# A change to a kernel

A Trainium2 kernel in Tile for eight cores. Each change is traced through the code before it is run; then its result is given, and at the end why.

## The inputs

From the reference program:

~~~python
D_MODEL = 1024
BATCH = 1
SEQ = 512
DEPTH = 2
D_MIX = D_MODEL
CA = D_MIX // 2
A_GROUPS = 8
CONV_WIDTH = 31
CB = D_MIX // 2
GB = 4
DB = CB // GB
CHUNK = 128
N_HEADS = 16
HEAD_DIM = D_MIX // N_HEADS
Q_BLOCK = 128
D_FF = 2816
N_EVEN = (DEPTH + 1) // 2
N_ODD = DEPTH // 2
EPS = 1e-6
kernel_name = "hybrid_conv_gmlp_stickbreaking_macaron"
_drawn_inputs = setup_float32
def setup_float32(seed: int = 0) -> dict:
    key = jax.random.key(0)
    ks = iter(jax.random.split(key, 32))
    f32 = jnp.float32
    def nrm(shape, fan_in):
        return jax.random.normal(next(ks), shape, f32) * (fan_in ** -0.5)
    def gain(shape):
        return 1.0 + 0.02 * jax.random.normal(next(ks), shape, f32)
    def bias(shape, s=0.02):
        return s * jax.random.normal(next(ks), shape, f32)
    return {
        "x": jax.random.normal(next(ks), (BATCH, SEQ, D_MODEL), f32),
        "g_ffn1": gain((DEPTH, D_MODEL)),
        "w_ffn1_gate": nrm((DEPTH, D_MODEL, D_FF), D_MODEL),
        "w_ffn1_up": nrm((DEPTH, D_MODEL, D_FF), D_MODEL),
        "w_ffn1_down": nrm((DEPTH, D_FF, D_MODEL), D_FF),
        "g_mix": gain((DEPTH, D_MODEL)),
        "w_in_ab": nrm((N_EVEN, D_MODEL, 2 * CA + 2 * CB), D_MODEL),
        "conv_w": nrm((N_EVEN, CONV_WIDTH, CA), CONV_WIDTH),
        "conv_b": bias((N_EVEN, CA)),
        "ln_a_g": gain((N_EVEN, CA)),
        "ln_a_b": bias((N_EVEN, CA)),
        "ln_v_g": gain((N_EVEN, GB, DB)),
        "ln_v_b": bias((N_EVEN, GB, DB)),
        "sp_w": nrm((N_EVEN, GB, CHUNK, CHUNK), CHUNK),
        "sp_b": 1.0 + bias((N_EVEN, GB, CHUNK), 0.1),
        "w_out_ab": nrm((N_EVEN, CA + CB, D_MODEL), CA + CB),
        "w_qkv": nrm((N_ODD, D_MODEL, 3 * D_MIX), D_MODEL),
        "w_o": nrm((N_ODD, D_MIX, D_MODEL), D_MIX),
        "g_ffn2": gain((DEPTH, D_MODEL)),
        "w_ffn2_gate": nrm((DEPTH, D_MODEL, D_FF), D_MODEL),
        "w_ffn2_up": nrm((DEPTH, D_MODEL, D_FF), D_MODEL),
        "w_ffn2_down": nrm((DEPTH, D_FF, D_MODEL), D_FF),
        "g_final": gain((D_MODEL,)),
    }
def setup_float32(seed=0):
    import zlib
    import numpy as np
    out = dict(_drawn_inputs(seed))
    spreads = {}
    factors = {'g_ffn1': 4.817,
     'g_mix': 2.753,
     'conv_b': 3.974,
     'ln_a_g': 7.214,
     'ln_a_b': 7.502,
     'ln_v_g': 7.275,
     'ln_v_b': 7.749,
     'g_ffn2': 6.987,
     'g_final': 2.824}
    for name, (base, spread) in spreads.items():
        noise = np.random.default_rng([zlib.crc32(name.encode()), seed]).standard_normal(out[name].shape)
        drawn = base * np.exp(spread * noise) if base else spread * noise
        out[name] = __import__('jax').numpy.asarray(drawn.astype(out[name].dtype))
    for name, factor in factors.items():
        out[name] = (out[name] * factor).astype(out[name].dtype)
    return out
def setup_inputs():
    return {k: jnp.asarray(v).astype(jnp.bfloat16) for k, v in setup_float32(0).items()}
~~~

## The kernel

This version passes the check below.

~~~python
from concourse import mybir
import concourse.bass as bass
from concourse.masks import make_identity
G = [list(range(8))]
BF = mybir.dt.bfloat16
F32 = mybir.dt.float32
ACT = mybir.ActivationFunctionType
ALU = mybir.AluOpType
AX = mybir.AxisListType
EPS = 1e-6
ALL8 = ("core_a", "core_b", "hbm")
def input_shard_spec():
    spec = {}
    for n in ("ffn1", "ffn2"):
        spec[f"w_{n}_gate"] = (None, None, ALL8)
        spec[f"w_{n}_up"] = (None, None, ALL8)
        spec[f"w_{n}_down"] = (None, ALL8, None)
    spec["conv_w"] = (None, None, ALL8)
    spec["conv_b"] = (None, ALL8)
    spec["ln_a_g"] = (None, ALL8)
    spec["ln_a_b"] = (None, ALL8)
    spec["ln_v_g"] = (None, ("core_a", "core_b"), "hbm")
    spec["ln_v_b"] = (None, ("core_a", "core_b"), "hbm")
    spec["sp_w"] = (None, ("core_a", "core_b"), None, None)
    spec["sp_b"] = (None, ("core_a", "core_b"), None)
    spec["w_o"] = (None, ALL8, None)
    return spec
def kernel(tc, ins, outs):
    nc = tc.nc
    out = outs[0]
    from contextlib import ExitStack
    ctx = ExitStack()
    with ctx:
        const = ctx.enter_context(tc.sbuf_pool(name="const", bufs=1))
        wp = ctx.enter_context(tc.sbuf_pool(name="wp", bufs=1))
        hp = ctx.enter_context(tc.sbuf_pool(name="hp", bufs=2))
        work = ctx.enter_context(tc.sbuf_pool(name="work", bufs=2))
        psm = ctx.enter_context(tc.psum_pool(name="psm", bufs=6))
        pst = ctx.enter_context(tc.psum_pool(name="pst", bufs=2))
        pid = nc.sync.partition_id()
        E_ = mybir.EngineType
        ctx.enter_context(tc.manual_schedule(engines={E_.PE, E_.Activation, E_.DVE, E_.Pool, E_.SP}))
        W = {}
        flat = {}
        queue = []
        def later(o, i):
            queue.append((o, i))
        def ffn_weights(n, l):
            t = wp.tile([128, 8704], BF, name=f"w_{n}_{l}")
            flat[n, l] = t
            g = t[:, 0:2816].rearrange("p (k f) -> p k f", k=8)
            u = t[:, 2816:5632].rearrange("p (k f) -> p k f", k=8)
            d = t[:, 5632:8704].rearrange("p (k f) -> p k f", k=3)
            W[n, l] = (g, u, d)
            gs = ins[f"w_{n}_gate"][l].rearrange("(k p) f -> p k f", p=128)
            us = ins[f"w_{n}_up"][l].rearrange("(k p) f -> p k f", p=128)
            ds_ = ins[f"w_{n}_down"][l]
            for q in range(2):
                later(g[:, 4 * q:4 * q + 4], gs[:, 4 * q:4 * q + 4])
                later(u[:, 4 * q:4 * q + 4], us[:, 4 * q:4 * q + 4])
            for q in range(3):
                w = min(128, 352 - 128 * q)
                later(d[0:w, q], ds_[128 * q:128 * q + w])
        def issue(n=1, after=None):
            for _ in range(min(n, len(queue))):
                o, i = queue.pop(0)
                dma = nc.sync.dma_start(out=o, in_=i)
                if after is not None:
                    tc.add_manual_dep(dma.ins, after.ins.name, mybir.DependencyInfo(mybir.DependencyClass.Sync, mybir.DependencyReason.DATA), reason="pace loads")
        warm = const.tile([128, 1], F32, name="warm")
        nc.vector.memset(warm[:], 0.0)
        nc.scalar.activation(warm[:], warm[:], ACT.Silu)
        vrowa = const.tile([16, 128], BF, name="vrowa")
        nc.scalar.dma_start(out=vrowa[:], in_=ins["g_ffn1"][:, :].rearrange("l (k p) -> (l k) p", p=128))
        xt = [const.tile([128, 1024], BF, name=f"xt{i}") for i in range(4)]
        def load_x(i):
            nc.sync.dma_start(out=xt[i][:], in_=ins["x"][0, i * 128:(i + 1) * 128, :])
        load_x(0)
        load_x(1)
        ffn_weights("ffn1", 0)
        issue(4)
        load_x(2)
        load_x(3)
        issue(3)
        xrow = const.tile([64, 1024], BF, name="xrow")
        for c in range(2):
            nc.sync.dma_start(out=xrow[32 * c:32 * c + 32], in_=ins["x"][0, bass.ds(pid * 32 + 256 * c, 32), :])
        vrow = const.tile([64, 128], BF, name="vrow")
        nc.vector.memset(vrow[:], 0.0)
        nc.sync.dma_start(out=vrow[0:16], in_=ins["g_mix"][:, :].rearrange("l (k p) -> (l k) p", p=128))
        nc.sync.dma_start(out=vrow[16:32], in_=ins["g_ffn2"][:, :].rearrange("l (k p) -> (l k) p", p=128))
        nc.sync.dma_start(out=vrow[32:40], in_=ins["g_final"][:].rearrange("(k p) -> k p", p=128))
        nc.sync.dma_start(out=vrow[41:42, 0:64], in_=ins["ln_a_g"][:, :])
        nc.sync.dma_start(out=vrow[42:43, 0:64], in_=ins["ln_a_b"][:, :])
        nc.sync.dma_start(out=vrow[48:63, :], in_=ins["conv_w"][0, 0:30, :].rearrange("(k j) c -> k (j c)", j=2))
        nc.sync.dma_start(out=vrow[63:64, 0:64], in_=ins["conv_w"][0, 30:31, :])
        cbrow = const.tile([1, 64], BF, name="cbrow")
        nc.sync.dma_start(out=cbrow[:], in_=ins["conv_b"][:, :])
        spw = const.tile([128, 128], BF, name="spw")
        nc.sync.dma_start(out=spw[:], in_=ins["sp_w"][0, 0])
        spb = const.tile([1, 128], BF, name="spb")
        nc.sync.dma_start(out=spb[:], in_=ins["sp_b"][0])
        lvg = const.tile([128, 64], BF, name="lvg")
        lvb = const.tile([128, 64], BF, name="lvb")
        nc.sync.dma_start(out=lvg[:], in_=ins["ln_v_g"][0].to_broadcast([128, 64]))
        nc.sync.dma_start(out=lvb[:], in_=ins["ln_v_b"][0].to_broadcast([128, 64]))
        win = wp.tile([128, 8, 320], BF, name="win")
        wi = ins["w_in_ab"][0].rearrange("(k p) f -> p k f", p=128)
        sib = nc.s_assert_within(pid + 1 - (pid % 2) * 2, 0, 7)
        for j, off in enumerate((pid * 64, pid * 64 + 512, pid * 64 + 1024, pid * 64 + 1536, sib * 64 + 1536)):
            later(win[:, :, 64 * j:64 * j + 64], wi[:, :, bass.ds(off, 64)])
        wout = wp.tile([128, 1024], BF, name="wout")
        for j in range(2):
            later(wout[64 * j:64 * j + 64], ins["w_out_ab"][0, bass.ds(pid * 64 + 512 * j, 64), :])
        ffn_weights("ffn2", 0)
        ffn_weights("ffn1", 1)
        wqkv = wp.tile([128, 8, 384], BF, name="wqkv")
        wq = ins["w_qkv"][0].rearrange("(k p) f -> p k f", p=128)
        for j in range(3):
            later(wqkv[:, :, 128 * j:128 * j + 128], wq[:, :, bass.ds(pid * 128 + 1024 * j, 128)])
        wo = wp.tile([128, 1024], BF, name="wo")
        later(wo[:], ins["w_o"][0])
        ffn_weights("ffn2", 1)
        ones = const.tile([128, 128], BF, name="ones")
        nc.vector.memset(ones[:], 1.0)
        ident = const.tile([128, 128], BF, name="ident")
        make_identity(nc, ident[:])
        mhalf = const.tile([128, 2], F32, name="mhalf")
        nc.vector.memset(mhalf[:], -0.5)
        onesd = const.tile([128, 128], BF, name="onesd")
        nc.vector.memset(onesd[:], 1.0 / 1024.0)
        nones = const.tile([128, 128], BF, name="nones")
        nc.vector.memset(nones[:], -1.0)
        negm = const.tile([128, 128], BF, name="negm")
        nc.vector.memset(negm[:], 0.0)
        ntri = const.tile([128, 128], BF, name="ntri")
        identf = const.tile([32, 32], F32, name="identf")
        nc.vector.tensor_copy(out=identf[:], in_=ident[0:32, 0:32])
        apad = const.tile([128, 544], BF, name="apad")
        wps_ = psm.tile([128, 128], F32, name="mm", tag="mm")
        for i in range(22):
            nc.tensor.matmul(wps_[:], ones[:], ones[:], start=True, stop=True)
        veca = const.tile([128, 16], F32, name="veca")
        vps = pst.tile([128, 16], BF, name="st", tag="st")
        nc.tensor.transpose(vps[:], vrowa[:], ident[0:16, 0:16])
        nc.vector.tensor_copy(out=veca[:], in_=vps[:])
        for i in range(12):
            nc.tensor.matmul(wps_[:], ones[:], ones[:], start=True, stop=True)
        vec = const.tile([128, 64], F32, name="vec")
        gcol = {("ffn1", 0): veca[:, 0:8], ("ffn1", 1): veca[:, 8:16], ("mix", 0): vec[:, 0:8], ("mix", 1): vec[:, 8:16],
                ("ffn2", 0): vec[:, 16:24], ("ffn2", 1): vec[:, 24:32], "final": vec[:, 32:40]}
        lag, lab = vec[0:64, 41:42], vec[0:64, 42:43]
        dconv = const.tile([128, 16, 64], BF, name="dconv")
        wsT = const.tile([128, 128], BF, name="wsT")
        hT = [None, None]
        def first_norm(c):
            h = [hp.tile([128, 8, 4, 32], BF, name=f"h{c}{q}", tag=f"h{c}{q}") for q in range(2)]
            hT[c] = (h, None)
            dgs = []
            for j in range(2):
                x = xt[2 * c + j]
                rs = work.tile([128, 1], F32, name="rs0")
                if c == 0:
                    sq = work.tile([128, 1024], BF, name="sqx", bufs=1)
                    ss = work.tile([128, 1], F32, name="ss0")
                    nc.scalar.activation(sq[:], x[:], ACT.Square, accum_out=ss[:])
                    nc.vector.tensor_scalar(out=rs[:], in0=ss[:], scalar1=1.0 / 1024.0, scalar2=EPS, op0=ALU.mult, op1=ALU.add)
                else:
                    bst = work.tile([128, 2, 6], F32, name="bst0")
                    for i in range(2):
                        nc.vector.bn_stats(out=bst[:, i, :], in_=x[:, 512 * i:512 * i + 512])
                    mv = work.tile([128, 2], F32, name="bmv0")
                    nc.vector.bn_aggr(out=mv[:], in_=bst[:])
                    m2 = work.tile([128, 1], F32, name="m20")
                    nc.vector.scalar_tensor_tensor(out=m2[:], in0=mv[:, 0:1], scalar=mv[:, 0:1], in1=mv[:, 1:2], op0=ALU.mult, op1=ALU.add)
                    nc.vector.tensor_scalar_add(out=rs[:], in0=m2[:], scalar1=EPS)
                nc.gpsimd.tensor_tensor(out=rs[:], in0=rs[:], in1=mhalf[:, 0:1], op=ALU.pow)
                dgs.append(rs)
            yield
            g = gcol["ffn1", 0]
            for j in range(2):
                x = xt[2 * c + j]
                dg = work.tile([128, 128], BF, name="dg")
                nc.vector.tensor_scalar_mul(out=dg[:], in0=ident[:], scalar1=dgs[j][:])
                for q in range(2):
                    tp = psm.tile([128, 4, 128], F32, name="mm", tag="mm")
                    for k in range(4):
                        kk = 4 * q + k
                        nc.tensor.matmul(tp[:, k, :], x[:, kk * 128:(kk + 1) * 128], dg[:], start=(k == 0), stop=(k == 3), skip_group_check=True)
                    if q == 0:
                        nc.vector.tensor_tensor(out=h[q][:, 4 * j:4 * j + 4], in0=tp[:].rearrange("p k (r t) -> p r k t", t=32),
                                                in1=g[:, 0:4].unsqueeze(1).unsqueeze(3).to_broadcast([128, 4, 4, 32]), op=ALU.mult)
                    else:
                        for k in range(4):
                            nc.scalar.activation(h[q][:, 4 * j:4 * j + 4, k, :], tp[:, k, :].rearrange("p (r t) -> p r t", t=32), ACT.Copy, scale=g[:, 4 + k:5 + k])
                if j == 0:
                    yield
            yield
        xo = [const.tile([128, 8, 32], F32, name=f"xo{c}") for c in range(2)]
        def own_x():
            xps = psm.tile([128, 8, 64], BF, name="mm", tag="mm")
            for k in range(8):
                nc.tensor.transpose(xps[:, k, :], xrow[:, k * 128:(k + 1) * 128], ident[0:64, 0:64])
            for c in range(2):
                nc.vector.tensor_copy(out=xo[c][:], in_=xps[:, :, 32 * c:32 * c + 32])
        def more_constants():
            nc.gpsimd.memset(apad[:], 0.0)
            vps = pst.tile([128, 64], BF, name="st", tag="st")
            nc.tensor.transpose(vps[:], vrow[:], ident[0:64, 0:64])
            nc.vector.tensor_copy(out=vec[:], in_=vps[:])
            id2 = const.tile([128, 64], F32, name="id2")
            nc.vector.tensor_add(out=id2[:], in0=ident[:, 0:64], in1=ident[:, 64:128])
            nc.vector.tensor_scalar_mul(out=id2[:], in0=id2[:], scalar1=0.5)
            nc.gpsimd.tensor_tensor(out=dconv[:], in0=id2[:].unsqueeze(1).to_broadcast([128, 16, 64]),
                                    in1=vec[:, 48:64].unsqueeze(2).to_broadcast([128, 16, 64]), op=ALU.mult)
            wps = pst.tile([128, 128], BF, name="st", tag="st")
            nc.tensor.transpose(wps[:], spw[:], ident[:])
            nc.vector.tensor_copy(out=wsT[:], in_=wps[:])
            nc.gpsimd.affine_select(out=wsT[:], in_=wsT[:], compare_op=ALU.is_ge, fill=0.0, base=0,
                                    pattern=[[1, 128]], channel_multiplier=-1)
            nc.gpsimd.affine_select(out=ntri[:], in_=nones[:], compare_op=ALU.is_ge, fill=0.0, base=0,
                                    pattern=[[-1, 128]], channel_multiplier=1)
            nc.gpsimd.affine_select(out=negm[:], in_=negm[:], compare_op=ALU.is_gt, fill=-30000.0, base=0,
                                    pattern=[[1, 128]], channel_multiplier=-1)
        ownr = [None, None]
        def preload(func):
            nc.scalar.activation(warm[:], warm[:], func)
        def rhs_of(h, k):
            return h[k // 4][:, :, k % 4, :]
        def norm_steps(c, stage_recv, scale, gkey, own_r, on_pe):
            x = xo[c]
            g = gcol[gkey]
            final = gkey == "final"
            sqs = []
            state = {}
            if final:
                rows = pst.tile([32, 1024], BF, name="st", tag="st")
            else:
                h = [hp.tile([128, 8, 4, 32], BF, name=f"h{c}{q}", tag=f"h{c}{q}") for q in range(2)]
                r = hp.tile([128, 8, 32], F32, name=f"r{c}", tag=f"r{c}")
            def piece(q):
                xq = x[:, 4 * q:4 * q + 4, :]
                if on_pe:
                    ps = psm.tile([128, 128], F32, name="mm", tag="mm")
                    for R in range(8):
                        nc.tensor.matmul(ps[:], ident[:], stage_recv[q][:, R, :], start=(R == 0), stop=(R == 7))
                    red = ps[:].rearrange("p (m t) -> p m t", t=32)
                else:
                    rt = work.tile([128, 4, 32], F32, name=f"red{c}")
                    nc.vector.tensor_reduce(out=rt[:].rearrange("p m t -> p (m t)"), in_=stage_recv[q][:].rearrange("p r f -> p f r"), axis=AX.X, op=ALU.add)
                    red = rt[:]
                if own_r is None:
                    nc.vector.scalar_tensor_tensor(out=xq, in0=red, scalar=scale, in1=xq, op0=ALU.mult, op1=ALU.add)
                else:
                    rr = work.tile([128, 4, 32], F32, name=f"rr{c}")
                    nc.vector.scalar_tensor_tensor(out=rr[:], in0=red, scalar=scale, in1=own_r.unsqueeze(1).to_broadcast([128, 4, 32]), op0=ALU.mult, op1=ALU.mult)
                    nc.vector.tensor_tensor(out=xq, in0=rr[:], in1=xq, op=ALU.add)
                xg = work.tile([128, 4, 32], BF, name=f"xg{c}")
                nc.vector.tensor_tensor(out=xg[:], in0=xq, in1=g[:, 4 * q:4 * q + 4].unsqueeze(2).to_broadcast([128, 4, 32]), op=ALU.mult)
                sq = work.tile([128, 4, 32], BF, name=f"sq{c}")
                nc.scalar.activation(sq[:], xq, ACT.Square)
                sqs.append(sq)
                if final:
                    for k in range(4):
                        nc.tensor.transpose(rows[:, (4 * q + k) * 128:(4 * q + k + 1) * 128], xg[:, k, :], ident[:])
                    return
                with tc.collective(replica_groups=G, shared_outs=[h[q][:]], sems=1, stream=f"ag{c}{q}") as cc:
                    inc = cc.remote_dma_broadcast_einops(h[q][:].rearrange("p r m t -> p r (m t)"), xg[:].rearrange("p m t -> p (m t)"),
                                                         remote_sem=cc.sems[0], repeat="R P F -> S P R F")
                    cc.wait_inc(cc.sems[0], inc, acquire=[h[q][:]])
            def stats():
                sps = pst.tile([32, 1], F32, name="st", tag="st")
                for k in range(8):
                    nc.tensor.matmul(sps[:], sqs[k // 4][:, k % 4, :], onesd[:, 0:1], start=(k == 0), stop=(k == 7))
                ms = work.tile([32, 1], F32, name=f"ms{c}")
                nc.vector.tensor_scalar_add(out=ms[:], in0=sps[:], scalar1=EPS)
                nc.gpsimd.tensor_tensor(out=ms[:], in0=ms[:], in1=mhalf[0:32, 0:1], op=ALU.pow)
                state["ms"] = ms
            def gather_rms():
                rps = pst.tile([128, 32], F32, name="st", tag="st")
                nc.tensor.matmul(rps[:], state["ms"][:].to_broadcast([32, 128]), identf[:], start=True, stop=True)
                rs = hp.tile([128, 32], F32, name=f"rsend{c}", tag=f"rsend{c}")
                nc.scalar.copy(out=rs[:], in_=rps[:])
                with tc.collective(replica_groups=G, shared_outs=[r[:]], sems=1, stream=f"rms{c}") as cc:
                    inc = cc.remote_dma_broadcast_einops(r[:], rs[:], remote_sem=cc.sems[0], repeat="R P F -> S P R F")
                    cc.wait_inc(cc.sems[0], inc, acquire=[r[:]])
                hT[c] = (h, r[:].rearrange("p r t -> p (r t)"))
                ownr[c] = rs[:]
            def gather_rows():
                y = work.tile([32, 1024], BF, name=f"y{c}")
                nc.scalar.activation(y[:, 0:512], rows[:, 0:512], ACT.Copy, scale=state["ms"][:])
                nc.vector.tensor_scalar_mul(out=y[:, 512:1024], in0=rows[:, 512:1024], scalar1=state["ms"][:])
                every = flat[("ffn1", "ffn2")[c], 0][0:32, 0:8192].rearrange("p (r f) -> p r f", r=8)
                with tc.collective(replica_groups=G, shared_outs=[every], sems=1, stream=f"fin{c}") as cc:
                    inc = cc.remote_dma_broadcast_einops(every, y[:], remote_sem=cc.sems[0], repeat="R P F -> S P R F")
                    cc.wait_inc(cc.sems[0], inc, acquire=[every])
                nc.sync.dma_start(out=out[0, 256 * c:256 * c + 256, :].rearrange("(r p) f -> p r f", p=32), in_=every)
            return [lambda: piece(0), lambda: piece(1), stats, gather_rows if final else gather_rms]
        def project_out(c, lhs, rhs, nk, recvs, dve=False):
            for q in range(2):
                stage = hp.tile([128, 8, 4, 32], BF, name=f"stage{c}{q}", tag=f"stage{c}{q}", bufs=1)
                for m2 in range(2):
                    ps = psm.tile([128, 2, 256], F32, name="mm", tag="mm")
                    for k in range(nk):
                        for mm in range(2):
                            m = 4 * q + 2 * m2 + mm
                            last = nc.tensor.matmul(ps[:, mm, :], lhs(k, m), rhs(k), start=(k == 0 and mm == 0), stop=(k == nk - 1), skip_group_check=True)
                    o = stage[:, :, 2 * m2:2 * m2 + 2, :].rearrange("p s m t -> p m s t")
                    i = ps[:].rearrange("p m (s t) -> p m s t", t=32)
                    if dve and m2 == 1:
                        nc.vector.tensor_copy(out=o, in_=i)
                    else:
                        nc.scalar.copy(out=o, in_=i)
                    if m2 == 0:
                        yield last
                recv = hp.tile([128, 8, 128], BF, name=f"recv{c}{q}", tag=f"recv{c}{q}", bufs=1)
                with tc.collective(replica_groups=G, shared_outs=[recv[:]], sems=1, stream=f"rs{c}{q}") as cc:
                    inc = cc.remote_dma_broadcast_einops(recv[:], stage[:].rearrange("p s m t -> p s (m t)"), remote_sem=cc.sems[0], rearrange="R P S F -> S P R F")
                    cc.wait_inc(cc.sems[0], inc, acquire=[recv[:]])
                recvs.append(recv)
                yield last
        def ffn(c, key, recvs):
            wg, wu, wd = W[key]
            acts = [None] * 3
            pss = {}
            sgs = {}
            def width(m):
                return 128 if m < 2 else 96
            for kind, m in (("g", 0), ("g", 1), ("u", 0), ("g", 2), ("u", 1), ("u", 2)):
                h, r = hT[c]
                mw = width(m)
                w = wg if kind == "g" else wu
                ps = psm.tile([128, 256], F32, name="mm", tag="mm")
                for k in range(8):
                    last = nc.tensor.matmul(ps[0:mw], w[:, k, m * 128:m * 128 + mw], rhs_of(h, k), start=(k == 0), stop=(k == 7))
                if kind == "g":
                    sg = work.tile([128, 256], F32, name=f"sg{c}{m}", bufs=1)
                    if r is None:
                        nc.scalar.activation(sg[0:mw], ps[0:mw], ACT.Silu)
                    else:
                        gn = work.tile([128, 256], F32, name="gn")
                        nc.vector.tensor_tensor(out=gn[0:mw], in0=ps[0:mw], in1=r[0:mw], op=ALU.mult)
                        nc.scalar.activation(sg[0:mw], gn[0:mw], ACT.Silu)
                    sgs[m] = sg
                else:
                    a = work.tile([128, 256], BF, name=f"act{c}{m}", bufs=1)
                    nc.vector.tensor_tensor(out=a[0:mw], in0=sgs[m][0:mw], in1=ps[0:mw], op=ALU.mult)
                    acts[m] = a
                yield last
            yield from project_out(c, lambda k, m: wd[0:width(k), k, m * 128:(m + 1) * 128], lambda k: acts[k][0:width(k)], 3, recvs)
        def token_major(ps, r, c):
            sb = work.tile([128, 256], BF, name=f"tmaj{c}")
            nc.vector.tensor_tensor(out=sb[:], in0=ps[:], in1=r, op=ALU.mult)
            tp = pst.tile([128, 2, 128], BF, name="st", tag="st")
            for j in range(2):
                nc.tensor.transpose(tp[:, j, :], sb[:, j * 128:(j + 1) * 128], ident[:])
            return tp
        def project_in(w, h):
            ps = psm.tile([128, 256], F32, name="mm", tag="mm")
            mw = w.shape[2]
            for k in range(8):
                last = nc.tensor.matmul(ps[0:mw], w[:, k, :], rhs_of(h, k), start=(k == 0), stop=(k == 7))
            return ps, last
        def conv_mixer(c, recvs):
            h, r = hT[c]
            c0 = 30 + 256 * c
            vg, last = project_in(win[:, :, 0:128], h)
            gn = work.tile([64, 256], F32, name="gnc")
            nc.vector.scalar_tensor_tensor(out=gn[:], in0=vg[64:128, :], scalar=0.5, in1=r[64:128], op0=ALU.mult, op1=ALU.mult)
            th = work.tile([64, 256], F32, name="th")
            nc.scalar.activation(th[:], gn[:], ACT.Tanh)
            val = work.tile([64, 256], F32, name="val")
            nc.vector.tensor_tensor(out=val[:], in0=vg[0:64, :], in1=r[0:64], op=ALU.mult)
            yield last
            vps, last = project_in(win[:, :, 192:320], h)
            nc.vector.scalar_tensor_tensor(out=apad[0:64, c0:c0 + 256], in0=th[:], scalar=1.0, in1=val[:], op0=ALU.add, op1=ALU.mult)
            nc.vector.scalar_tensor_tensor(out=apad[64:128, c0 - 1:c0 + 255], in0=th[:], scalar=1.0, in1=val[:], op0=ALU.add, op1=ALU.mult)
            sb = work.tile([128, 256], BF, name="tmaj")
            nc.vector.tensor_tensor(out=sb[:], in0=vps[:], in1=r, op=ALU.mult)
            yield last
            ups = psm.tile([128, 256], F32, name="mm", tag="mm")
            for k in range(8):
                last = nc.tensor.matmul(ups[64:128, :], win[:, k, 128:192], rhs_of(h, k), start=(k == 0), stop=(k == 7))
            us = work.tile([128, 256], F32, name="us")
            nc.vector.tensor_tensor(out=us[64:128], in0=ups[64:128], in1=r[64:128], op=ALU.mult)
            yield last
            y = psm.tile([128, 2, 64], F32, name="mm", tag="mm")
            for j in range(2):
                for kk in range(16):
                    t0 = 2 * kk + 256 * c + 128 * j
                    nc.tensor.matmul(y[:, j, :], apad[:, t0:t0 + 128], dconv[:, kk, :], start=(j == 0 and kk == 0), stop=False, skip_group_check=True)
                last = nc.tensor.matmul(y[:, j, :], ones[0:1, :], cbrow[:], start=False, stop=True, skip_group_check=True)
            sts = work.tile([128, 2, 6], F32, name="sts")
            for j in range(2):
                nc.vector.bn_stats(out=sts[:, j, :], in_=y[:, j, :])
            stg = hp.tile([128, 8, 2, 6], F32, name=f"stg{c}", tag=f"stg{c}")
            with tc.collective(replica_groups=G, shared_outs=[stg[:]], sems=1, stream=f"st{c}") as cc:
                inc = cc.remote_dma_broadcast_einops(stg[:].rearrange("p r j s -> p r (j s)"), sts[:].rearrange("p j s -> p (j s)"), remote_sem=cc.sems[0], repeat="R P F -> S P R F")
                cc.wait_inc(cc.sems[0], inc, acquire=[stg[:]])
            yield last
            tp = pst.tile([128, 2, 128], BF, name="st", tag="st")
            for j in range(2):
                nc.tensor.transpose(tp[:, j, :], sb[:, j * 128:(j + 1) * 128], ident[:])
            st = work.tile([128, 2, 6], F32, name="bst")
            mv = work.tile([128, 2, 2], F32, name="bmv")
            for j in range(2):
                nc.vector.bn_stats(out=st[:, j], in_=tp[:, j, :])
            for j in range(2):
                nc.vector.bn_aggr(out=mv[:, j], in_=st[:, j])
            vr = work.tile([128, 2], F32, name="vr")
            nc.vector.tensor_scalar_add(out=vr[:], in0=mv[:, :, 1], scalar1=EPS)
            nc.gpsimd.tensor_tensor(out=vr[:], in0=vr[:], in1=mhalf[:], op=ALU.pow)
            vb = work.tile([128, 2, 64], BF, name="vbf")
            for j in range(2):
                vn = work.tile([128, 64], F32, name=f"vn{j}")
                nc.vector.scalar_tensor_tensor(out=vn[:], in0=tp[:, j, 0:64], scalar=mv[:, j, 0:1], in1=lvg[:], op0=ALU.subtract, op1=ALU.mult)
                nc.vector.scalar_tensor_tensor(out=vb[:, j], in0=vn[:], scalar=vr[:, j:j + 1], in1=lvb[:], op0=ALU.mult, op1=ALU.add)
            yield last
            spp = psm.tile([128, 256], F32, name="mm", tag="mm")
            for j in range(2):
                nc.tensor.matmul(spp[64:128, j * 128:(j + 1) * 128], vb[:, j], wsT[:], start=(j == 0), stop=False, skip_group_check=True)
                last = nc.tensor.matmul(spp[64:128, j * 128:(j + 1) * 128], ones[0:1, 0:64], spb[:], start=False, stop=True, skip_group_check=True)
            ab = work.tile([128, 256], BF, name=f"ab{c}", bufs=1)
            nc.vector.tensor_tensor(out=ab[64:128], in0=us[64:128], in1=spp[64:128], op=ALU.mult)
            yield last
            mva = work.tile([128, 2, 2], F32, name="mva")
            for j in range(2):
                nc.vector.bn_aggr(out=mva[:, j], in_=stg[:, :, j, :])
            rn = work.tile([128, 2], F32, name="rn")
            nc.vector.tensor_scalar_add(out=rn[:], in0=mva[:, :, 1], scalar1=EPS)
            nc.gpsimd.tensor_tensor(out=rn[:], in0=rn[:], in1=mhalf[:], op=ALU.pow)
            an = work.tile([128, 2, 64], BF, name="an")
            for j in range(2):
                nc.vector.tensor_scalar(out=an[:, j], in0=y[:, j, :], scalar1=mva[:, j, 0:1], scalar2=rn[:, j:j + 1], op0=ALU.subtract, op1=ALU.mult)
            at = pst.tile([64, 2, 128], BF, name="st", tag="st")
            for j in range(2):
                last = nc.tensor.transpose(at[:, j, :], an[:, j], ident[:])
            nc.scalar.activation(ab[0:64], at[:].rearrange("p j t -> p (j t)"), ACT.Silu, bias=lab, scale=lag)
            yield last
            yield from project_out(c, lambda k, m: wout[:, m * 128:(m + 1) * 128], lambda k: ab[:], 1, recvs, dve=True)
        kT = const.tile([128, 512], BF, name="kT")
        vS = const.tile([128, 4, 128], BF, name="vS")
        def attention(c, recvs):
            h, r = hT[c]
            ps, last = project_in(wqkv[:, :, 128:256], h)
            nc.vector.tensor_tensor(out=kT[:, 256 * c:256 * c + 256], in0=ps[:], in1=r, op=ALU.mult)
            yield last
            qT = work.tile([128, 256], BF, name="qT")
            ps, last = project_in(wqkv[:, :, 0:128], h)
            nc.vector.scalar_tensor_tensor(out=qT[:], in0=ps[:], scalar=0.125, in1=r, op0=ALU.mult, op1=ALU.mult)
            yield last
            ps, last = project_in(wqkv[:, :, 256:384], h)
            sb = work.tile([128, 256], BF, name="tmaj")
            nc.vector.tensor_tensor(out=sb[:], in0=ps[:], in1=r, op=ALU.mult)
            yield last
            nb = 2 * c + 2
            lo = [128 if i == nb - 1 else 0 for i in range(nb)]
            sp = {}
            aa = {}
            def logits(hd, i2):
                p0 = 64 * hd
                t = psm.tile([128, 2, 256], F32, name="mm", tag="mm")
                for i in (2 * i2, 2 * i2 + 1):
                    zz = t[:, i % 2, :]
                    nc.tensor.matmul(zz[:, lo[i]:256], kT[p0:p0 + 64, i * 128:(i + 1) * 128], qT[p0:p0 + 64, lo[i]:256],
                                     start=(i % 2 == 0), stop=False, skip_group_check=True)
                    if i >= nb - 2:
                        d0 = 0 if i == nb - 2 else 128
                        nc.tensor.matmul(zz[:, d0:d0 + 128], ident[:], negm[:], start=False, stop=False, skip_group_check=True)
                return t
            for hd in range(2):
                for i2 in reversed(range(nb // 2)):
                    t = logits(hd, i2)
                    s = work.tile([128, 2, 256], BF, name=f"sp{hd}{i2}", bufs=1)
                    for i in (2 * i2 + 1, 2 * i2):
                        if i == nb - 1 or i == nb - 2:
                            nc.scalar.activation(s[:, i % 2, lo[i]:256], t[:, i % 2, lo[i]:256], ACT.Softplus)
                        sp[i, hd] = s[:, i % 2, :]
                    if i2 != nb // 2 - 1:
                        nc.scalar.activation(s[:], t[:], ACT.Softplus)
                if hd == 0:
                    tp = pst.tile([128, 2, 128], BF, name="st", tag="st")
                    for j in range(2):
                        nc.tensor.transpose(tp[:, j, :], sb[:, j * 128:(j + 1) * 128], ident[:])
                    nc.vector.tensor_copy(out=vS[:, 2 * c:2 * c + 2, :], in_=tp[:])
                else:
                    preload(ACT.Exp)
                yield last
            for hd in range(2):
                for i2 in reversed(range(nb // 2)):
                    t = logits(hd, i2)
                    a = work.tile([128, 2, 256], BF, name=f"at{hd}{i2}", bufs=1)
                    for i in (2 * i2 + 1, 2 * i2):
                        for j in range(i, nb):
                            last = nc.tensor.matmul(t[:, i % 2, lo[j]:256], (ntri if j == i else nones)[:], sp[j, hd][:, lo[j]:256],
                                                    start=False, stop=(j == nb - 1), skip_group_check=True)
                        if i == nb - 1 or i == nb - 2:
                            nc.scalar.activation(a[:, i % 2, lo[i]:256], t[:, i % 2, lo[i]:256], ACT.Exp)
                        aa[i, hd] = a[:, i % 2, :]
                    if i2 != nb // 2 - 1:
                        nc.scalar.activation(a[:], t[:], ACT.Exp)
                if hd == 1:
                    preload(ACT.Softplus if c == 0 else ACT.Silu)
                yield last
            ops_ = psm.tile([128, 256], F32, name="mm", tag="mm")
            for hd in range(2):
                p0 = 64 * hd
                for i in range(nb):
                    last = nc.tensor.matmul(ops_[p0:p0 + 64, lo[i]:256], vS[:, i, p0:p0 + 64], aa[i, hd][:, lo[i]:256], start=(i == 0), stop=(i == nb - 1), skip_group_check=True)
            oT = work.tile([128, 256], BF, name="oT")
            nc.vector.tensor_copy(out=oT[:], in_=ops_[:])
            yield last
            yield from project_out(c, lambda k, m: wo[:, m * 128:(m + 1) * 128], lambda k: oT[:], 1, recvs, dve=True)
        stages = [
            (lambda c, rv: ffn(c, ("ffn1", 0), rv), 0.5, ("mix", 0)),
            (conv_mixer, 1.0, ("ffn2", 0)),
            (lambda c, rv: ffn(c, ("ffn2", 0), rv), 0.5, ("ffn1", 1)),
            (lambda c, rv: ffn(c, ("ffn1", 1), rv), 0.5, ("mix", 1)),
            (attention, 1.0, ("ffn2", 1)),
            (lambda c, rv: ffn(c, ("ffn2", 1), rv), 0.5, "final"),
        ]
        steps = [None, None]
        norms = [[], []]
        lastmm = [None]
        def half(c):
            for st, (fn, scale, gkey) in enumerate(stages):
                recvs = []
                own = None
                it = fn(c, recvs)
                for last in it:
                    if own is None and st in (0, 2, 3, 5):
                        own = ownr[c]
                    if len(recvs) == 2:
                        norms[c].extend(norm_steps(c, recvs, scale, gkey, own, (st, c) in ((0, 1), (1, 0), (3, 1), (4, 0), (5, 1))))
                    lastmm[0] = last
                    yield
        steps = [half(0), half(1)]
        def run(script):
            for ch in script:
                if ch in "AB":
                    next(steps["AB".index(ch)])
                elif ch in "ab":
                    norms["ab".index(ch)].pop(0)()
                elif ch == "L":
                    issue(1, lastmm[0])
        prep = first_norm(0)
        for _ in prep:
            pass
        prep = first_norm(1)
        run("A")
        next(prep)
        run("AAAL")
        next(prep)
        run("AAL")
        next(prep)
        run("AL")
        own_x()
        run("AL")
        more_constants()
        run("ALA")
        run("aBLBaBLBLBaLBaBLBBLB")
        ffn_a = "bALAbALAAbAALbALAA"
        ffn_b = ffn_a.replace("A", "B").replace("b", "a")
        run("AbAbALbALbBBABALBAALAAABBaBBaBBBaa")
        run(ffn_a)
        run(ffn_b)
        run(ffn_a)
        run(ffn_b)
        preload(ACT.Softplus)
        run("AbAbAbAAbBBAABAAAAABBaaBBaaBBBBB")
        run(ffn_a)
        run(ffn_b)
        run("bbbb")
~~~

## The check

Each version is built for the chip and then run in the instruction-level simulator with its race detector on. The run must end, and the outputs must be finite and agree with the reference within bounds. A version can fail by a data race, a semaphore race, a deadlock, NaN or inf, wrong values, a read of memory that it has not written, or a refusal by the build. The simulator fills memory that was never written with NaN and refuses most reads of bytes that still belong to an earlier tile. Tile gives a tile its slot at its first write; tiles of one tag take their slots in the order in which the code first writes them, while other ready work may be reordered; a deadlock over slots is found when the kernel is built. The race detector takes semaphore waits and drains, with what follows from them, as order. Queue order serves between TensorE's matmuls and transposes, except in the row-tile case below; on another engine it does not order a compute instruction's write after an earlier compute instruction's read, whatever the distance. It also counts as data races, when nothing orders them, two engines on one PSUM bank and 32-partition quadrant, reads included; two matmuls from different row tiles of one tiling mode into one bank and quadrant; and two Pool instructions in which different Q7 cores both read or both write the same 16 partitions, the cores being counted from each operand's start partition. A wait on an engine's compute instruction covers its earlier compute instructions. Most reads of SBUF or PSUM bytes last written under another tensor's name are refused, padding included.

## Change 1, to the kernel above

~~~diff
--- before.py
+++ after.py
@@ -117,7 +117,8 @@
         wqkv = wp.tile([128, 8, 384], BF, name="wqkv")
         wq = ins["w_qkv"][0].rearrange("(k p) f -> p k f", p=128)
         for j in range(3):
-            later(wqkv[:, :, 128 * j:128 * j + 128], wq[:, :, bass.ds(pid * 128 + 1024 * j, 128)])
+            for q in range(2):
+                later(wqkv[:, 4 * q:4 * q + 4, 128 * j:128 * j + 128], wq[:, 4 * q:4 * q + 4, bass.ds(pid * 128 + 1024 * j, 128)])
         wo = wp.tile([128, 1024], BF, name="wo")
         later(wo[:], ins["w_o"][0])
         ffn_weights("ffn2", 1)
@@ -234,7 +235,7 @@
             sqs = []
             state = {}
             if final:
-                rows = pst.tile([32, 1024], BF, name="st", tag="st")
+                xgs = []
             else:
                 h = [hp.tile([128, 8, 4, 32], BF, name=f"h{c}{q}", tag=f"h{c}{q}") for q in range(2)]
                 r = hp.tile([128, 8, 32], F32, name=f"r{c}", tag=f"r{c}")
@@ -258,11 +259,13 @@
                 xg = work.tile([128, 4, 32], BF, name=f"xg{c}")
                 nc.vector.tensor_tensor(out=xg[:], in0=xq, in1=g[:, 4 * q:4 * q + 4].unsqueeze(2).to_broadcast([128, 4, 32]), op=ALU.mult)
                 sq = work.tile([128, 4, 32], BF, name=f"sq{c}")
-                nc.scalar.activation(sq[:], xq, ACT.Square)
+                if on_pe:
+                    nc.vector.tensor_tensor(out=sq[:], in0=xq, in1=xq, op=ALU.mult)
+                else:
+                    nc.scalar.activation(sq[:], xq, ACT.Square)
                 sqs.append(sq)
                 if final:
-                    for k in range(4):
-                        nc.tensor.transpose(rows[:, (4 * q + k) * 128:(4 * q + k + 1) * 128], xg[:, k, :], ident[:])
+                    xgs.append(xg)
                     return
                 with tc.collective(replica_groups=G, shared_outs=[h[q][:]], sems=1, stream=f"ag{c}{q}") as cc:
                     inc = cc.remote_dma_broadcast_einops(h[q][:].rearrange("p r m t -> p r (m t)"), xg[:].rearrange("p m t -> p (m t)"),
@@ -276,11 +279,20 @@
                 nc.vector.tensor_scalar_add(out=ms[:], in0=sps[:], scalar1=EPS)
                 nc.gpsimd.tensor_tensor(out=ms[:], in0=ms[:], in1=mhalf[0:32, 0:1], op=ALU.pow)
                 state["ms"] = ms
+                if final:
+                    for q in range(2):
+                        rows = psm.tile([32, 512], BF, name="mm", tag="mm")
+                        for k in range(4):
+                            nc.tensor.transpose(rows[:, k * 128:(k + 1) * 128], xgs[q][:, k, :], ident[:])
+                        state[q] = rows
             def gather_rms():
                 rps = pst.tile([128, 32], F32, name="st", tag="st")
                 nc.tensor.matmul(rps[:], state["ms"][:].to_broadcast([32, 128]), identf[:], start=True, stop=True)
                 rs = hp.tile([128, 32], F32, name=f"rsend{c}", tag=f"rsend{c}")
-                nc.scalar.copy(out=rs[:], in_=rps[:])
+                if on_pe:
+                    nc.vector.tensor_copy(out=rs[:], in_=rps[:])
+                else:
+                    nc.scalar.copy(out=rs[:], in_=rps[:])
                 with tc.collective(replica_groups=G, shared_outs=[r[:]], sems=1, stream=f"rms{c}") as cc:
                     inc = cc.remote_dma_broadcast_einops(r[:], rs[:], remote_sem=cc.sems[0], repeat="R P F -> S P R F")
                     cc.wait_inc(cc.sems[0], inc, acquire=[r[:]])
@@ -288,8 +300,8 @@
                 ownr[c] = rs[:]
             def gather_rows():
                 y = work.tile([32, 1024], BF, name=f"y{c}")
-                nc.scalar.activation(y[:, 0:512], rows[:, 0:512], ACT.Copy, scale=state["ms"][:])
-                nc.vector.tensor_scalar_mul(out=y[:, 512:1024], in0=rows[:, 512:1024], scalar1=state["ms"][:])
+                nc.scalar.activation(y[:, 0:512], state[0][:], ACT.Copy, scale=state["ms"][:])
+                nc.vector.tensor_scalar_mul(out=y[:, 512:1024], in0=state[1][:], scalar1=state["ms"][:])
                 every = flat[("ffn1", "ffn2")[c], 0][0:32, 0:8192].rearrange("p (r f) -> p r f", r=8)
                 with tc.collective(replica_groups=G, shared_outs=[every], sems=1, stream=f"fin{c}") as cc:
                     inc = cc.remote_dma_broadcast_einops(every, y[:], remote_sem=cc.sems[0], repeat="R P F -> S P R F")
@@ -307,7 +319,7 @@
                             last = nc.tensor.matmul(ps[:, mm, :], lhs(k, m), rhs(k), start=(k == 0 and mm == 0), stop=(k == nk - 1), skip_group_check=True)
                     o = stage[:, :, 2 * m2:2 * m2 + 2, :].rearrange("p s m t -> p m s t")
                     i = ps[:].rearrange("p m (s t) -> p m s t", t=32)
-                    if dve and m2 == 1:
+                    if dve == 2 or dve and m2 == 1:
                         nc.vector.tensor_copy(out=o, in_=i)
                     else:
                         nc.scalar.copy(out=o, in_=i)
@@ -384,12 +396,32 @@
             us = work.tile([128, 256], F32, name="us")
             nc.vector.tensor_tensor(out=us[64:128], in0=ups[64:128], in1=r[64:128], op=ALU.mult)
             yield last
+            tp = pst.tile([128, 2, 128], BF, name="st", tag="st")
+            for j in range(2):
+                nc.tensor.transpose(tp[:, j, :], sb[:, j * 128:(j + 1) * 128], ident[:])
+            st = work.tile([128, 2, 6], F32, name="bst")
+            mv = work.tile([128, 2, 2], F32, name="bmv")
+            for j in range(2):
+                nc.vector.bn_stats(out=st[:, j], in_=tp[:, j, :])
+            for j in range(2):
+                nc.vector.bn_aggr(out=mv[:, j], in_=st[:, j])
+            vr = work.tile([128, 2], F32, name="vr")
+            nc.vector.tensor_scalar_add(out=vr[:], in0=mv[:, :, 1], scalar1=EPS)
+            nc.gpsimd.tensor_tensor(out=vr[:], in0=vr[:], in1=mhalf[:], op=ALU.pow)
+            vb = work.tile([128, 2, 64], BF, name="vbf")
+            for j in range(2):
+                vn = work.tile([128, 64], F32, name=f"vn{j}")
+                nc.vector.scalar_tensor_tensor(out=vn[:], in0=tp[:, j, 0:64], scalar=mv[:, j, 0:1], in1=lvg[:], op0=ALU.subtract, op1=ALU.mult)
+                nc.vector.scalar_tensor_tensor(out=vb[:, j], in0=vn[:], scalar=vr[:, j:j + 1], in1=lvb[:], op0=ALU.mult, op1=ALU.add)
+            yield last
             y = psm.tile([128, 2, 64], F32, name="mm", tag="mm")
             for j in range(2):
                 for kk in range(16):
                     t0 = 2 * kk + 256 * c + 128 * j
                     nc.tensor.matmul(y[:, j, :], apad[:, t0:t0 + 128], dconv[:, kk, :], start=(j == 0 and kk == 0), stop=False, skip_group_check=True)
                 last = nc.tensor.matmul(y[:, j, :], ones[0:1, :], cbrow[:], start=False, stop=True, skip_group_check=True)
+                if j == 0:
+                    yield last
             sts = work.tile([128, 2, 6], F32, name="sts")
             for j in range(2):
                 nc.vector.bn_stats(out=sts[:, j, :], in_=y[:, j, :])
@@ -397,24 +429,6 @@
             with tc.collective(replica_groups=G, shared_outs=[stg[:]], sems=1, stream=f"st{c}") as cc:
                 inc = cc.remote_dma_broadcast_einops(stg[:].rearrange("p r j s -> p r (j s)"), sts[:].rearrange("p j s -> p (j s)"), remote_sem=cc.sems[0], repeat="R P F -> S P R F")
                 cc.wait_inc(cc.sems[0], inc, acquire=[stg[:]])
-            yield last
-            tp = pst.tile([128, 2, 128], BF, name="st", tag="st")
-            for j in range(2):
-                nc.tensor.transpose(tp[:, j, :], sb[:, j * 128:(j + 1) * 128], ident[:])
-            st = work.tile([128, 2, 6], F32, name="bst")
-            mv = work.tile([128, 2, 2], F32, name="bmv")
-            for j in range(2):
-                nc.vector.bn_stats(out=st[:, j], in_=tp[:, j, :])
-            for j in range(2):
-                nc.vector.bn_aggr(out=mv[:, j], in_=st[:, j])
-            vr = work.tile([128, 2], F32, name="vr")
-            nc.vector.tensor_scalar_add(out=vr[:], in0=mv[:, :, 1], scalar1=EPS)
-            nc.gpsimd.tensor_tensor(out=vr[:], in0=vr[:], in1=mhalf[:], op=ALU.pow)
-            vb = work.tile([128, 2, 64], BF, name="vbf")
-            for j in range(2):
-                vn = work.tile([128, 64], F32, name=f"vn{j}")
-                nc.vector.scalar_tensor_tensor(out=vn[:], in0=tp[:, j, 0:64], scalar=mv[:, j, 0:1], in1=lvg[:], op0=ALU.subtract, op1=ALU.mult)
-                nc.vector.scalar_tensor_tensor(out=vb[:, j], in0=vn[:], scalar=vr[:, j:j + 1], in1=lvb[:], op0=ALU.mult, op1=ALU.add)
             yield last
             spp = psm.tile([128, 256], F32, name="mm", tag="mm")
             for j in range(2):
@@ -471,7 +485,7 @@
             for hd in range(2):
                 for i2 in reversed(range(nb // 2)):
                     t = logits(hd, i2)
-                    s = work.tile([128, 2, 256], BF, name=f"sp{hd}{i2}", bufs=1)
+                    s = work.tile([128, 2, 256], BF, name=f"sp{c}{hd}{i2}", bufs=1)
                     for i in (2 * i2 + 1, 2 * i2):
                         if i == nb - 1 or i == nb - 2:
                             nc.scalar.activation(s[:, i % 2, lo[i]:256], t[:, i % 2, lo[i]:256], ACT.Softplus)
@@ -484,7 +498,8 @@
                         nc.tensor.transpose(tp[:, j, :], sb[:, j * 128:(j + 1) * 128], ident[:])
                     nc.vector.tensor_copy(out=vS[:, 2 * c:2 * c + 2, :], in_=tp[:])
                 else:
-                    preload(ACT.Exp)
+                    if c == 1:
+                        preload(ACT.Exp)
                 yield last
             for hd in range(2):
                 for i2 in reversed(range(nb // 2)):
@@ -499,8 +514,8 @@
                         aa[i, hd] = a[:, i % 2, :]
                     if i2 != nb // 2 - 1:
                         nc.scalar.activation(a[:], t[:], ACT.Exp)
-                if hd == 1:
-                    preload(ACT.Softplus if c == 0 else ACT.Silu)
+                if hd == 1 and c == 1:
+                    preload(ACT.Silu)
                 yield last
             ops_ = psm.tile([128, 256], F32, name="mm", tag="mm")
             for hd in range(2):
@@ -510,7 +525,7 @@
             oT = work.tile([128, 256], BF, name="oT")
             nc.vector.tensor_copy(out=oT[:], in_=ops_[:])
             yield last
-            yield from project_out(c, lambda k, m: wo[:, m * 128:(m + 1) * 128], lambda k: oT[:], 1, recvs, dve=True)
+            yield from project_out(c, lambda k, m: wo[:, m * 128:(m + 1) * 128], lambda k: oT[:], 1, recvs, dve=2 - c)
         stages = [
             (lambda c, rv: ffn(c, ("ffn1", 0), rv), 0.5, ("mix", 0)),
             (conv_mixer, 1.0, ("ffn2", 0)),
@@ -547,27 +562,27 @@
         for _ in prep:
             pass
         prep = first_norm(1)
+        run("AL")
+        next(prep)
+        run("LLALLALLALLALA")
+        next(prep)
+        next(prep)
+        run("ALA")
+        own_x()
         run("A")
-        next(prep)
-        run("AAAL")
-        next(prep)
-        run("AAL")
-        next(prep)
-        run("AL")
-        own_x()
-        run("AL")
         more_constants()
-        run("ALA")
-        run("aBLBaBLBLBaLBaBLBBLB")
-        ffn_a = "bALAbALAAbAALbALAA"
+        run("A")
+        run("aBLBaBLBBaLBBaBBB")
+        ffn_a = "bALAbALAALbAAbAAA"
         ffn_b = ffn_a.replace("A", "B").replace("b", "a")
-        run("AbAbALbALbBBABALBAALAAABBaBBaBBBaa")
+        run("AbALbAbAAbALBBLBAALAAAABBBaaaBaBBBBB")
         run(ffn_a)
         run(ffn_b)
         run(ffn_a)
         run(ffn_b)
         preload(ACT.Softplus)
-        run("AbAbAbAAbBBAABAAAAABBaaBBaaBBBBB")
+        run("AbAbAbAbALBBBBBLAAAAAAALBBaaBaaLBBBB")
         run(ffn_a)
+        run("L" * len(queue))
         run(ffn_b)
         run("bbbb")
~~~

### Trace

1. The hunks in order.
- `wqkv`: three queued loads become six, split on k (0:4, 4:8).
- `norm_steps`: the `rows` tile in `pst` goes; a list `xgs` keeps the two `xg` tiles. The square moves to VectorE where `on_pe`.
- `stats`: when final, two `rows` tiles [32, 512] BF in `psm` tag "mm" take the transposes, kept as `state[0]` and `state[1]`.
- `gather_rms`: the `rps` copy moves to VectorE where `on_pe`. `gather_rows` reads `state[q]`.
- `project_out`: `dve == 2` puts both copies on VectorE.
- `conv_mixer`: the `tp`/`vb` block moves before `y`, and a yield appears after j = 0.
- `attention`: `sp` names gain c; preloads only for c = 1; `dve=2 - c`.
- Scripts: steps and L marks are redistributed, with a final flush.

2. Do the scripts match the generators? `ffn` yields 6 + 4 = 10. Conv now yields vg, vps, ups, tp, y0, y1, spp, at = 8, plus 4 = 12. Attention yields 3 + 2 + 2 + 1 + 4 = 12.
Stage 0 for A: "AL" 1, "LLALLALLALLALA" 5, "ALA" 2, "A" 1, "A" 1 = 10. For B, "aBLBaBLBBaLBBaBBB" has 10 B and 4 a.
Conv script "AbALbAbAAbALBBLBAALAAAABBBaaaBaBBBBB": A 6 + 2 + 4 = 12; B 3 + 3 + 1 + 5 = 12; a 4; b 4.
`ffn_a` has 10 A and 4 b; `ffn_b` becomes "aBLBaBLBBLaBBaBBB", 10 B and 4 a. Attention: A 5 + 7 = 12, B 5 + 2 + 1 + 4 = 12, a 4, b 4. All counts close.

3. Is every `pop(0)` fed, and each `hT[c]` set before use? Norms are appended at a stage's last yield. In conv, b1 to b4 (norm of stage 0) come before B1; the a steps come after A12. In attention, b4 precedes B1 and the a steps follow A12. In ffn pairs, the a steps run during B, before the next A stage. Each `gather_rms` therefore precedes the step that reads `hT` and `ownr`.

4. Is each weight load issued before its first read? After `issue(4)` and `issue(3)` the queue holds win 5, wout 2, ffn2_0 7, ffn1_1 7, wqkv 6, wo 1, ffn2_1 7 = 35. L marks before conv: 1 + 9 + 1 + 3 = 14, which covers win, wout and ffn2_0. Conv adds 4 (18) and the first ffn pair 6 (24), against 21 needed for ffn1_1. The next pair gives 30, against 28 for wqkv and wo. Attention gives 34. The 35th is `d` q = 2 of ffn2_1, issued by the first L of the last `ffn_a`, after A1; its first read is in `project_out` at A7. B reads later. The flush then has an empty queue. The two wqkv halves cover k 0 to 7.

5. Can a paced load run with `lastmm[0]` None or close a cycle? The first L follows the first A. Each dependency points to a matmul earlier in program order, and LL merely repeats the same wait. With program order on all five engines no forward wait arises.

6. The first norm of half 1: `next(prep)` comes once after A1 and twice after A6. Its three pieces (stats, j = 0, j = 1) finish before B1. The two `rs0` tiles sit in two slots until then, with no third allocation. `own_x` and `more_constants` still precede the first a step, which reads `xo` and `vec`.

7. Does the moved conv block find its inputs? `sb` is written in yield 2 and transposed in yield 4. `lvg`, `lvb` and `mhalf` are constants. `vb` lives from A4 to A7 and B4 comes after A7, so two "vbf" slots suffice. `us`: A3, B3, then A7 reads A's; two slots hold them. "tmaj" likewise: A4 has read A's before B2 writes.

8. Does `y` held across the new yield starve tag "mm"? A's `y` is written from A5 and last read in A8. Between come B1 vg, B2 vps, B3 ups and A7 spp: five tiles of six. B's `y` spans B5 to B8, with two PE reductions of a and spp: four. The open group between j = 0 and j = 1 sees only `rps` of `gather_rms`, in another bank, so its `first_mm` clears nothing of `y`; the Trainium skill's PSUM page makes that clearing per bank and quadrant.

9. `apad`: does B2 disturb A's taps? A's y reads columns up to 158 + 127 = 285; B2 writes column 285 on partitions 64 to 127. A6 precedes B2, and Tile tracks the read before the write. That column meets the zero in `vrow[63, 64:128]` for the missing tap 31, and `apad` was zeroed.

10. VectorE square: inputs `xq` twice, both SBUF float32 and the same partitions; output BF. The quadrant rule is kept. `sq` is read by TensorE and its slot was freed by TensorE.
For `rs` written by VectorE: its slot, two norms back, was read by VectorE as `own_r`. Could that be an unordered write after read? For c = 0, stage 4 reuses the slot of stage 2, read in stage 3's pieces. The new write needs `rps`, hence `ms`, `sps` and stage 4's VectorE squares, issued after those reads. TensorE's wait on a later VectorE instruction covers the reads, and VectorE waits back. For c = 1, stage 3 reuses stage 1's slot, closed by the same chain.

11. Final rows: `xgs` holds two tiles of tag `xg{c}` with two slots, and no third is made. Each `rows` is 1024 bytes in its own bank, with even unit-step runs as BF transposes need. ScalarE and VectorE now read different banks. `state` keys are "ms", 0 and 1. In `ffn_b`, stats is followed by B6 and B7, then `gather_rows`: two rows plus two tiles, within six. Nothing in that interval waits on a later step.

12. `project_out`: `True == 2` is false, so conv keeps m2 = 1 on VectorE; attention gives 2 for c = 0 and 1 for c = 1. A VectorE copy from PSUM into BF SBUF is legal. Both halves of `stage` are written before the send.

13. Attention order is A1 to A5, B1 to B5, A6 onward. A's `sp` must outlive B's softplus: with a shared bufs=1 tag, B4 would wait for A7, which is behind it in program order. The names sp000, sp010 and sp100 to sp111 are distinct, which closes that. `at00` and `at10` of A are last read in A8, before B6 writes. `qT` has two slots. `kT` and `vS` halves are disjoint. `t` is read in its own step.
Dropped preloads change only table loads; a pass of the compiler back end places those, by the ScalarE page. `warm` stays finite.

14. Space: `sp` grows by two 1024-byte tiles per partition. The rough total is 21 KiB const, 83 KiB weights, 38 KiB hp and 53 KiB work, near 195 KiB against about 208. The margin exceeds 5 KiB.

15. Collectives keep one program order on all cores; each send and its wait stay together, and `stg` is read in A8 after its wait in A6. Pool operands all start at partition 0, so moving `vr`'s pow changes no core assignment.

16. No fault was found. The riskiest access is A's `sp` across B's softplus, closed by `name=f"sp{c}{hd}{i2}"`; next is the VectorE-written `rs`, closed by the chain in step 10. The forecast is a pass, with residual risk in slot behaviour under the new interleaving.

Verdict before the run: it passes the check (chance of passing: 90 in 100).

### Result

The version passed the check.

## Why change 1 passed

A near version deadlocked:

~~~text
concourse.bass_interp.DeadlockException: Deadlock detected!
Tile sp00_1920 (needed by I-1921, InstActivation from kernel.py::494) is waiting for a slot of tag 'sp00' (without tag= or offset=, a tile's tag is its name) of pool 'work' (bufs=1); all of that tag's slots are held by sp00_1853.
If the tiles on a line above must be live at the same time, raise bufs= for their tag or give some of them another tag.
Core 0, ins I-1932, InstActivation from kernel.py::491 deadlocked waiting for instruction I-1921, InstActivation from kernel.py::494 to start in instruction I-1932
[cut]
~~~

From that version to this one:

~~~diff
--- before.py
+++ after.py
@@ -486,5 +486,5 @@
                 for i2 in reversed(range(nb // 2)):
                     t = logits(hd, i2)
-                    s = work.tile([128, 2, 256], BF, name=f"sp{hd}{i2}", bufs=1)
+                    s = work.tile([128, 2, 256], BF, name=f"sp{c}{hd}{i2}", bufs=1)
                     for i in (2 * i2 + 1, 2 * i2):
                         if i == nb - 1 or i == nb - 2:
@@ -565,5 +565,5 @@
         run("AL")
         next(prep)
-        run("LALALALALA")
+        run("LLALLALLALLALA")
         next(prep)
         next(prep)
~~~

The riskiest place is attention, where the new script runs A1 to A5, then B1 to B5, then A6. Half A writes its softplus tiles in A4 and A5; the matmuls with `sp[j, hd]` read them in A6 (head 0) and A7 (head 1). Half B writes its own in B4 and B5, while A's are live. `name=f"sp{c}{hd}{i2}", bufs=1` gives each half its own tag, so B4 finds a free slot.

The near version differed there in `name=f"sp{hd}{i2}"`. Its message says sp00_1920 waits for the one slot of tag `sp00`, held by sp00_1853: B4's tile behind A4's. I-1921 is the full-tile Softplus that B4 reaches at i2 = 0, and I-1932 queues behind it. The holder's readers are in A6, later in program order under `manual_schedule`; that they make up the cut remainder of the cycle is likely.

The rule, from the message and the check's statement, is that with `bufs=1` a tile takes its tag's slot at first write and waits until the earlier holder is released. The kernel before the change used the shared name safely because its script put A6 and A7 before B4.

On a chip. No chip run of this version is shown, and a pass in the simulator leaves that open.

The trace in hindsight. The forecast was right. Step 13 decided it, naming the separate tags and the deadlock that sharing would cause.

Step 13 is false in "B4 would wait for A7": B4 writes the head 0 tile, whose last reads are in A6; B5 would be the one waiting for A7.

Step 15 is false in "after its wait in A6": `cc.wait_inc` there only declares the count, and the `bn_aggr` reads of `stg` in A8 wait through `acquire=[stg[:]]`. The conclusion stands.

The script counts and the 35 queued loads recount correctly. The pass settles step 16's doubt over slots under the new interleaving and the space estimate of step 14.

To carry over. When a script change lets one half start a stage before the other half's tiles have been read, check every `bufs=1` name both halves share: the later writer can deadlock unless it comes after the earlier tile's last reader in program order, uses another tag, or `bufs=` is raised for the tag.
